# A change to a kernel

A Trainium2 kernel in Tile. Each change is traced through the code before it is run; then its result is given, and at the end why.

## The inputs

From the reference program:

~~~python
D_MODEL = 1024
BATCH = 1
SEQ = 512
DEPTH = 2
N_ATTN_HEADS = 8
HEAD_DIM = D_MODEL // 16
ATTN_DIM = N_ATTN_HEADS * HEAD_DIM
Q_BLOCK = 128
FORGET_BIAS_MEAN = 3.0
POOL_WINDOWS = (2, 4, 8, 16)
N_POOL_GROUPS = len(POOL_WINDOWS)
POOL_GROUP_DIM = D_MODEL // 8
POOL_DIM = N_POOL_GROUPS * POOL_GROUP_DIM
EVEN_IN_DIM = 3 * ATTN_DIM + N_ATTN_HEADS + POOL_DIM
EVEN_MIX_DIM = ATTN_DIM + POOL_DIM
CONV_DIM = D_MODEL
CONV_WIDTH = 31
D_FF = 2816
FFN_CONV_WIDTH = 3
EPS = 1e-6
N_EVEN = (DEPTH + 1) // 2
N_ODD = DEPTH // 2
kernel_name = "fox_pool_conformer_convffn_hybrid"
_drawn_inputs = setup_inputs
def setup_inputs(seed: int = 0) -> dict:
    key = jax.random.key(seed)
    ks = jax.random.split(key, 24)
    nrm = lambda k, shape, s: jax.random.normal(k, shape, jnp.float32) * s
    d = D_MODEL
    return {
        "x": nrm(ks[0], (BATCH, SEQ, d), 1.0),
        "even_norm_g": 1.0 + nrm(ks[1], (N_EVEN, d), 0.05),
        "even_w_in": nrm(ks[2], (N_EVEN, d, EVEN_IN_DIM), d ** -0.5),
        "even_b_f": FORGET_BIAS_MEAN + nrm(ks[3], (N_EVEN, N_ATTN_HEADS), 0.5),
        "even_q_norm_g": 1.0 + nrm(ks[4], (N_EVEN, HEAD_DIM), 0.05),
        "even_k_norm_g": 1.0 + nrm(ks[5], (N_EVEN, HEAD_DIM), 0.05),
        "even_w_pool": nrm(ks[6], (N_EVEN, N_POOL_GROUPS, POOL_GROUP_DIM, POOL_GROUP_DIM), POOL_GROUP_DIM ** -0.5),
        "even_pool_scale": 1.0 + nrm(ks[7], (N_EVEN, POOL_DIM), 0.1),
        "even_w_out": nrm(ks[8], (N_EVEN, EVEN_MIX_DIM, d), EVEN_MIX_DIM ** -0.5),
        "odd_norm_g": 1.0 + nrm(ks[9], (N_ODD, d), 0.05),
        "odd_w_pw1": nrm(ks[10], (N_ODD, d, 2 * CONV_DIM), d ** -0.5),
        "odd_dw_w": nrm(ks[11], (N_ODD, CONV_WIDTH, CONV_DIM), CONV_WIDTH ** -0.5),
        "odd_dw_b": nrm(ks[12], (N_ODD, CONV_DIM), 0.02),
        "odd_ln_g": 1.0 + nrm(ks[13], (N_ODD, CONV_DIM), 0.05),
        "odd_ln_b": nrm(ks[14], (N_ODD, CONV_DIM), 0.02),
        "odd_w_pw2": nrm(ks[15], (N_ODD, CONV_DIM, d), CONV_DIM ** -0.5),
        "ffn_norm_g": 1.0 + nrm(ks[16], (DEPTH, d), 0.05),
        "ffn_w_up": nrm(ks[17], (DEPTH, d, 2 * D_FF), d ** -0.5),
        "ffn_conv_w": nrm(ks[18], (DEPTH, FFN_CONV_WIDTH, 2 * D_FF), FFN_CONV_WIDTH ** -0.5),
        "ffn_conv_b": nrm(ks[19], (DEPTH, 2 * D_FF), 0.02),
        "ffn_w_down": nrm(ks[20], (DEPTH, D_FF, d), D_FF ** -0.5),
    }
def setup_inputs(seed=0):
    import zlib
    import numpy as np
    out = dict(_drawn_inputs(seed))
    spreads = {}
    factors = {'even_q_norm_g': 6.48,
     'even_k_norm_g': 5.615,
     'odd_dw_b': 3.219,
     'odd_ln_b': 6.405,
     'ffn_conv_b': 3.261}
    for name, (base, spread) in spreads.items():
        noise = np.random.default_rng([zlib.crc32(name.encode()), seed]).standard_normal(out[name].shape)
        drawn = base * np.exp(spread * noise) if base else spread * noise
        out[name] = __import__('jax').numpy.asarray(drawn.astype(out[name].dtype))
    for name, factor in factors.items():
        out[name] = (out[name] * factor).astype(out[name].dtype)
    return out
~~~

## The kernel

This version passes the check below. Parts that the changes do not touch are left out, as marked.

~~~python
import itertools
import math
from contextlib import ExitStack
import concourse.bass as bass
import concourse.tile as tile
from concourse import mybir
from concourse._compat import with_exitstack
from concourse.masks import make_identity
F32 = mybir.dt.float32
F32R = mybir.dt.float32r
AF = mybir.ActivationFunctionType
ALU = mybir.AluOpType
AX = mybir.AxisListType
P = 128
T = 512
D = 1024
KT = D // P
H = 8
HD = 64
TC = T // 32
NPAIR = H // 2
QB = T // P
DFF = 2816
FT = DFF // P
CW = 31
ENGINES = {"pe": mybir.EngineType.PE, "v": mybir.EngineType.DVE, "s": mybir.EngineType.Activation,
           "g": mybir.EngineType.Pool, "sp": mybir.EngineType.SP}
WINDOWS = (2, 4, 8, 16)
PAD = 16
EPS = 1e-6
MASKED = -1e30
_COLS = (
# ... lines 33 to 40 left out
NCOL = _n
FIRST = COL["odd_g"]
class Plan:
    def __init__(self, free, slots):
        self.free, self.tasks = dict(free), []
        self.slots = {k: [min(free.values())] * n for k, n in slots.items()}
    def add(self, engine, cost, key, fn, *after, lag=0.0, take=(), give=()):
        self.tasks.append((engine, cost, key, fn, after, lag, take, give))
        return len(self.tasks) - 1
# ... lines 50 to 81 left out
def hybrid_trunk(ctx: ExitStack, tc: tile.TileContext, x, prm, w_qk, w_v, w_f, w_u, w_pool,
                 w_out, w_pw1, w_dw, w_pw2, w_up, w_down, out):
    nc = tc.nc
    V, S, G, PE = nc.vector, nc.scalar, nc.gpsimd, nc.tensor
    cst = ctx.enter_context(tc.tile_pool(name="cst", bufs=1))
    per = ctx.enter_context(tc.tile_pool(name="per", bufs=1))
    wp = ctx.enter_context(tc.tile_pool(name="wp", bufs=3))
    ps = ctx.enter_context(tc.tile_pool(name="ps", bufs=1, space=bass.MemoryType.PSUM))
    BANKS = {"ps": 3, "s": 4, "o": 1}
    def bank(tag="ps"):
        return ps.tile([P, T], F32, tag=tag, name="bank", bufs=BANKS[tag])
    turn = itertools.cycle(["ps", "s", "ps", "s", "ps", "s", "s", "o"])
    pt = cst.tile([P, NCOL], F32, name="pt")
    res = {"x": per.tile([P, KT, T], F32, tag="x", name="xr")}
    def col(name, i=0, n=1):
        c = COL[name] + i
        return pt[:, c:c + n]
    ones_m = cst.tile([P, P], F32, name="ones_m")
    V.memset(ones_m, 1.0 / D)
    eps = cst.tile([P, 1], F32, name="eps")
    V.memset(eps, EPS)
    warm = cst.tile([P, 1], F32, name="warm")
    S.activation(out=warm, in_=eps, func=AF.Copy)
    ident = cst.tile([P, P], F32, name="ident")
    make_identity(nc, ident)
    def load_raw(src, shape):
        raw = wp.tile([P, *shape], F32, tag="wr", name="raw", bufs=3)
        nc.sync.dma_start(out=raw, in_=src)
        return raw
    def w_high(raw, shape):
        wh = wp.tile([P, *shape], F32R, tag="wh", name="wh", bufs=3)
        S.activation(out=wh, in_=raw, func=AF.Copy)
        return wh
    def w_low(raw, wh, shape, on=V):
        wl = wp.tile([P, *shape], F32R, tag="wl", name="wl", bufs=3)
        on.tensor_tensor(out=wl, in0=raw, in1=wh.bitcast(F32), op=ALU.subtract)
        return wl
    def load_parts(raw, shape, on=V):
        wh = w_high(raw, shape)
        return wh, w_low(raw, wh, shape, on)
    def load(src, shape, on=V):
        return load_parts(load_raw(src, shape), shape, on)
    def products(acc, terms, first=True, last=True):
        n = len(terms)
        for i, (ah, al, bh, bl) in enumerate(terms):
            PE.matmul(acc, lhsT=ah, rhs=bh, start=(first and i == 0), stop=False)
            PE.matmul(acc, lhsT=ah, rhs=bl, start=False, stop=False)
            PE.matmul(acc, lhsT=al, rhs=bh, start=False, stop=(last and i == n - 1))
    def split(src, h, l, g=None):
        if g is None:
            S.activation(out=h, in_=src, func=AF.Copy)
            V.tensor_tensor(out=l, in0=src, in1=h.bitcast(F32), op=ALU.subtract)
        else:
            S.activation(out=h, in_=src, func=AF.Identity, scale=g)
            V.scalar_tensor_tensor(out=l, in0=src, scalar=g, in1=h.bitcast(F32),
                                   op0=ALU.mult, op1=ALU.subtract)
    def fold(src, pool):
        t = pool.tile([P, TC, 32], F32, tag="tt", name="fold")
        V.transpose(out=t.rearrange("p a b -> p (a b)"), in_=src)
        return t[:, :, 0:1]
    def unfold(dst, src):
        V.transpose(out=dst.rearrange("p (a b) -> p a b", b=32), in_=src.to_broadcast([P, TC, 32]))
    def inv_sqrt(src, pool, n=TC):
        r = pool.tile([P, 2 * TC, 1], F32, tag="r16", name="r16", bufs=2)[:, 0:n]
        S.activation(out=r, in_=src, func=AF.Sqrt, bias=eps)
        V.reciprocal(out=r, in_=r)
        return r
    class Normed:
        def __init__(self, gname, goff, tmp):
            self.g, self.goff, self.tmp = gname, goff, tmp
            self.h = per.tile([P, KT, T], F32R, tag="xh", name="xh")
            self.l = per.tile([P, KT, T], F32R, tag="xl", name="xl")
            self.s = per.tile([P, T], F32, tag="ssum", name="ssum")
            self.r = per.tile([P, T], F32, tag="rstd", name="rstd")
        def add(self, k):
            split(res["x"][:, k], self.h[:, k], self.l[:, k], col(self.g, self.goff + k))
            if k == 0:
                S.activation(out=self.s, in_=res["x"][:, k], func=AF.Square)
            else:
                sq = self.tmp.tile([P, T], F32, tag="tt", name="sq")
                S.activation(out=sq, in_=res["x"][:, k], func=AF.Square)
                V.tensor_tensor(out=self.s, in0=self.s, in1=sq, op=ALU.add)
        def finish(self):
            ms = bank("o")
            PE.matmul(ms, lhsT=ones_m, rhs=self.s, start=True, stop=True)
            m16 = fold(ms, self.tmp)
            r16 = inv_sqrt(m16, self.tmp)
            unfold(self.r, r16)
            return m16, r16
    def residual(acc, n, nxt):
        xn = res["x"][:, n]
        V.tensor_tensor(out=xn, in0=acc, in1=xn, op=ALU.add)
        if nxt is None:
            nc.sync.dma_start(out=out[:, n], in_=xn)
        else:
            nxt.add(n)
    own = [slice(0, HD), slice(HD, P)]
    def even_layer(next_norm):
        with tc.tile_pool(name="att", bufs=1) as at, tc.tile_pool(name="att2", bufs=2) as a2, \
                tc.tile_pool(name="att4", bufs=4) as a4:
            idle = bank("o")
            for _ in range(11):
                PE.matmul(idle[:, 0:P], lhsT=ones_m, rhs=ones_m, start=True, stop=True)
            nc.sync.dma_start(out=pt[:, :FIRST], in_=prm[:, :FIRST])
            first_w = (w_f, w_qk[4], w_qk[0])
            raws = [wp.tile([P, KT, P], F32, tag="wr", name="raw", bufs=3) for _ in first_w]
            parts = [(wp.tile([P, KT, P], F32R, tag="wh", name="wh", bufs=3),
                      wp.tile([P, KT, P], F32R, tag="wl", name="wl", bufs=3)) for _ in first_w]
            K2 = KT // 2
            nrm = Normed("even_g", 0, a4)
            accs0 = [bank() for _ in first_w]
            nc.sync.dma_start(out=res["x"][:, 0], in_=x[:, 0])
            for k0 in (0, K2):
                half = slice(k0, k0 + K2)
                for raw, w in zip(raws, first_w):
                    nc.sync.dma_start(out=raw[:, half], in_=w[:, half])
                for k in range(k0 + 1, min(k0 + K2 + 1, KT)):
                    nc.sync.dma_start(out=res["x"][:, k], in_=x[:, k])
            nc.sync.dma_start(out=pt[:, FIRST:], in_=prm[:, FIRST:])
            for k in range(KT):
                nrm.add(k)
                if k % K2 == 0:
                    half = slice(k, k + K2)
                    for raw, (wh, wl) in zip(raws, parts):
                        S.activation(out=wh[:, half], in_=raw[:, half], func=AF.Copy)
                        V.tensor_tensor(out=wl[:, half], in0=raw[:, half],
                                        in1=wh[:, half].bitcast(F32), op=ALU.subtract)
                for acc, (wh, wl) in zip(accs0, parts):
                    products(acc, [(wh[:, k], wl[:, k], nrm.h[:, k], nrm.l[:, k])],
                             first=(k == 0), last=(k == KT - 1))
            def steps(acc, wh, wl):
                for k in range(KT):
                    products(acc, [(wh[:, k], wl[:, k], nrm.h[:, k], nrm.l[:, k])],
                             first=(k == 0), last=(k == KT - 1))
                    yield
            def project(wh, wl):
                acc = bank()
                for _ in steps(acc, wh, wl):
                    pass
                return acc
            m16, r16 = nrm.finish()
            eps_x = at.tile([P, TC, 1], F32, name="eps_x")
            V.tensor_scalar(out=eps_x, in0=m16, scalar1=EPS, scalar2=EPS * EPS - EPS,
                            op0=ALU.mult, op1=ALU.add)
            rtok = at.tile([P, QB, 1], F32, name="rtok")
# ... lines 227 to 230 left out
            at.tile([P, 40], F32, name="gap0")
            ones_h = at.tile([P, P], F32, name="ones_h")
# ... lines 233 to 235 left out
            qg8 = at.tile([P, 1], F32, name="qg8")
            V.tensor_scalar(out=qg8, in0=col("q_g"), scalar1=1.0 / math.sqrt(HD), scalar2=None,
                            op0=ALU.mult)
            at.tile([P, 56], F32, name="gap1")
            ident_r = at.tile([P, P], F32R, name="ident_r")
            V.tensor_copy(out=ident_r, in_=ident)
            msk = at.tile([P, P], F32, name="msk")
# ... lines 243 to 245 left out
            msk_r = at.tile([P, P], F32R, name="msk_r")
            V.tensor_copy(out=msk_r, in_=msk)
            oth = [own[1], own[0]]
            qB = [at.tile([P, 2, T], F32R, name=f"qB{i}") for i in range(2)]
            f = at.tile([P, T], F32, tag="k0", name="f")
            V.tensor_tensor(out=f, in0=accs0[0], in1=nrm.r, op=ALU.mult)
            e = at.tile([P, T + 64], F32, tag="u", name="e")[:, 0:T]
# ... lines 253 to 258 left out
            c = at.tile([P, T], F32, tag="mx", name="c")
            V.memset(e, 1.0)
            V.tensor_tensor_scan(out=c, data0=e, data1=f, initial=0.0, op0=ALU.mult, op1=ALU.add)
            ch = at.tile([P, T], F32R, tag="mxh", name="ch")
            cl = at.tile([P, T], F32R, tag="mxl", name="cl")
            split(c, ch, cl)
            ch, cl = ch.bitcast(F32), cl.bitcast(F32)
            def rows_of(out, i):
                t = a4.tile([P, T], F32, tag="tt", name="rows")
                V.tensor_scalar(out=t, in0=ch, scalar1=col("rows", 3 * i),
                                scalar2=col("rows", 3 * i + 2), op0=ALU.mult, op1=ALU.add)
                V.scalar_tensor_tensor(out=out, in0=cl, scalar=col("rows", 3 * i + 1), in1=t,
                                       op0=ALU.mult, op1=ALU.add)
            rows_q = a4.tile([P, T], F32, tag="tt", name="rows_q")
# ... lines 273 to 276 left out
            rows_k = at.tile([P, T], F32, tag="k0", name="rows_k")
            rows_of(rows_k, 1)
            vhl = per.tile([P, KT, T], F32R, tag="x", name="vhl")
            vh, vl = vhl[:, 0:QB], vhl[:, QB:]
            def values():
                accs = [bank(t) for t in ("s",) * 4]
                for j in range(KT // 2):
                    wh, wl = load(w_v[:, 2 * j:2 * j + 2], [2, T])
                    for t in range(QB):
                        tk = slice(t * P, (t + 1) * P)
                        products(accs[t], [(nrm.h[:, k, tk], nrm.l[:, k, tk], wh[:, k - 2 * j],
                                            wl[:, k - 2 * j]) for k in (2 * j, 2 * j + 1)],
                                 first=(j == 0), last=(j == KT // 2 - 1))
                for t in range(QB):
                    split(accs[t], vh[:, t], vl[:, t], rtok[:, t])
            mh = at.tile([P, KT, T], F32R, name="mh")
            ml = at.tile([P, KT, T], F32R, name="ml")
            def square(acc):
                sq = a4.tile([P, T], F32, tag="tt", name="sq")
                S.activation(out=sq, in_=acc, func=AF.Square)
                return sq
            def mean_square(sq):
                ms = bank("o")
                PE.matmul(ms, lhsT=ones_h, rhs=sq, start=True, stop=True)
                return fold(ms, a4)
            def qk_finish(pr, acc_k, acc_q, m_k, m_q):
                m = at.tile([P, 4, TC, 1], F32, tag="m", name="m")[:, 0:2]
                V.tensor_tensor(out=m[:, 0], in0=m_k, in1=eps_x, op=ALU.add)
                V.tensor_tensor(out=m[:, 1], in0=m_q, in1=eps_x, op=ALU.add)
                r = inv_sqrt(m.rearrange("p a b o -> p (a b) o"), a4, 2 * TC)
                nrmd = []
                for i, (acc, g) in enumerate(((acc_k, col("k_g")), (acc_q, qg8))):
                    t = a4.tile([P, T], F32, tag="tt", name="fac")
                    unfold(t, r[:, i * TC:(i + 1) * TC])
                    V.scalar_tensor_tensor(out=t, in0=acc, scalar=g, in1=t, op0=ALU.mult,
                                           op1=ALU.mult)
                    nrmd.append(t)
                    yield
                kn, qn = nrmd
                kA = a2.tile([P, 2, T], F32R, tag="kA", name="kA")
                kB = a2.tile([P, 2, T], F32R, tag="kB", name="kB")
                qA = a2.tile([P, 2, T], F32R, tag="qA", name="qA")
                for b in range(2):
                    o, p = own[b], oth[b]
                    S.activation(out=kA[o, b], in_=kn[o], func=AF.Copy)
                    S.activation(out=qA[o, b], in_=qn[o], func=AF.Copy)
                    S.activation(out=qA[p, b], in_=qn[o], func=AF.Copy)
                    V.tensor_tensor(out=kA[p, b], in0=kn[o], in1=kA[o, b].bitcast(F32),
                                    op=ALU.subtract)
                    V.tensor_tensor(out=qB[pr % 2][o, b], in0=qn[o], in1=qA[o, b].bitcast(F32),
                                    op=ALU.subtract)
                    yield
                    G.tensor_copy(out=kB[o, b], in_=kA[o, b].bitcast(F32))
                    V.tensor_scalar(out=kB[p, b], in0=rows_k[p],
                                    scalar1=col("head", 2 * pr + b)[p], scalar2=None,
                                    op0=ALU.mult)
                    yield
                ready[pr] = kA, kB, qA, qB[pr % 2]
            def pool_mix(g, acc):
                w = WINDOWS[g]
                u = at.tile([P, T + 64], F32, tag="u", name="u")[:, 0:PAD + T]
                G.memset(u[:, 0:PAD], 0.0)
                V.tensor_tensor(out=u[:, PAD:], in0=acc, in1=nrm.r, op=ALU.mult)
                yield
                cur, sh = u, 1
                while sh < w:
                    nx = a2.tile([P, PAD + T], F32, tag="us", name="us")
# ... lines 344 to 349 left out
                mx = at.tile([P, T], F32, tag="mx", name="mx")
# ... lines 351 to 357 left out
                xh = at.tile([P, T], F32R, tag="mxh", name="mxh")
                xl = at.tile([P, T], F32R, tag="mxl", name="mxl")
                split(mx, xh, xl)
                wh, wl = load(w_pool[:, g], [P])
                for _ in range(4):
                    yield
                acc = bank()
                products(acc, [(wh, wl, xh, xl)])
                split(acc, mh[:, NPAIR + g], ml[:, NPAIR + g], col("pool_scale", g))
            def out_step(job, k, first, last):
                acc, wh, wl = job
                products(acc, [(wh[:, k], wl[:, k], mh[:, k], ml[:, k])], first, last)
            ready, started, did = {}, [], []
            EARLY = [(n, k) for k in (4, 5, 0, 1, 6, 2) for n in range(2)]
            EARLY += [(2, k) for k in (4, 5, 6, 0, 1, 2, 7)]
            jobs = [("k", 2), ("q", 2), ("u", 0), ("k", 3), ("q", 3), ("u", 1), ("u", 2),
                    ("u", 3)]
            source = {"k": lambda i: w_qk[4 + i], "q": lambda i: w_qk[i], "u": lambda i: w_u[i]}
            def fill():
                def fetch(n):
                    return load(source[jobs[n][0]](jobs[n][1]), [KT, P], G)
                later = [(1, finish1)]
                acc, sq, ms = {}, {}, {}
                w = fetch(0)
                for n, (kind, i) in enumerate(jobs):
                    nxt_w = fetch(n + 1) if n + 1 < len(jobs) else None
                    acc[kind] = bank()
                    for _ in steps(acc[kind], *w):
                        yield
                        later = [(t - 1, f) for t, f in later
                                 if t > 1 or next(f, later) is not later]
                    w = nxt_w
                    if kind == "u":
                        later.append((1, pool_mix(i, acc["u"])))
                        continue
                    sq[kind] = square(acc[kind])
                    def stats(kind=kind, i=i, got=dict(acc), sq=sq[kind]):
                        ms[kind] = mean_square(sq)
                        yield
                        if kind == "q":
                            yield from qk_finish(i, got["k"], got["q"], ms["k"], ms["q"])
                    later.append((3, stats()))
                for n, k in EARLY:
                    if n == 2 and later:
                        for _, f in later:
                            for _ in f:
                                yield
                        later = []
                    if n == len(started):
                        started.append((bank(), *load(w_out[n], [KT, P], G)))
                        did.append([])
                    out_step(started[n], k, not did[n], False)
                    did[n].append(k)
                    yield
                    later = [(t - 1, f) for t, f in later
                             if t > 1 or next(f, later) is not later]
                for _, f in later:
                    for _ in f:
                        yield
            m_k, m_q = mean_square(square(accs0[1])), mean_square(square(accs0[2]))
            for _ in qk_finish(0, accs0[1], accs0[2], m_k, m_q):
                pass
            values()
            accs1 = [project(*load(source[t](1), [KT, P])) for t in "kq"]
            m_k, m_q = mean_square(square(accs1[0])), mean_square(square(accs1[1]))
            finish1 = qk_finish(1, accs1[0], accs1[1], m_k, m_q)
            def logits(pr, b, qb):
                kA, kB, qA, qb_ = ready[pr]
                n = (qb + 1) * P
                tk = slice(qb * P, n)
                s = bank("s")
                sn = s[:, 0:n]
                PE.matmul(sn, lhsT=qA[:, b, tk], rhs=kA[:, b, 0:n], start=True, stop=False)
                PE.matmul(sn, lhsT=qb_[:, b, tk], rhs=kB[:, b, 0:n], start=False, stop=False)
                PE.matmul(s[:, tk], lhsT=ident_r, rhs=msk_r, start=False, stop=True)
                nm = a4.tile([P, 1], F32, tag="nm", name="nm")
                V.tensor_reduce(out=nm, in_=sn, axis=AX.X, op=ALU.max, negate=True)
                p = a4.tile([P, T], F32, tag="p", name="p", bufs=3)
                z = a4.tile([P, 1], F32, tag="z", name="z")
                S.activation(out=p[:, 0:n], in_=sn, func=AF.Exp, bias=nm, accum_out=z)
                V.reciprocal(out=z, in_=z)
                V.tensor_scalar(out=p[:, 0:n], in0=p[:, 0:n], scalar1=z, scalar2=None,
                                op0=ALU.mult)
                return p
            def turned(p, qb, ph, pl):
                pT = bank("s")
                for j in range(qb + 1):
                    PE.transpose(pT[:, j * P:(j + 1) * P], p[:, j * P:(j + 1) * P], ident)
                at_ = slice(qb, 4 * qb + 1, 3)
                with tc.high_priority():
                    split(pT[:, 0:(qb + 1) * P].rearrange("p (j q) -> p j q", q=P), ph[:, at_],
                          pl[:, at_])
            def weighted(pr, b, ph, pl):
                acc = bank("o")
                vc = slice(pr * P, (pr + 1) * P)
                for j in range(QB):
                    blk = slice(4 * j, 3 * j + QB)
                    products(acc[:, j * P:T], [(vh[:, j, vc], vl[:, j, vc], ph[:, blk], pl[:, blk])],
                             first=(j == 0), last=(j == QB - 1))
                split(acc[own[b]], mh[own[b], pr], ml[own[b], pr])
            PACE = 2.3
# ... lines 459 to 461 left out
            with tc.manual_schedule(engines={mybir.EngineType.PE}):
                pend = [logits(*items[0]), logits(*items[1])]
                after = None
                for i, (pr, b, qb) in enumerate(items):
                    if qb == QB - 1:
                        ph = at.tile([P, 13, P], F32R, tag="ph", name="ph")
                        pl = at.tile([P, 13, P], F32R, tag="pl", name="pl")
                    ahead = items[min(i + 2, len(items) - 1)]
                    while done < PACE * (i + 1) or ahead[0] not in ready:
                        done += 1
                        if next(fl, 0) == 0:
                            break
                    if i + 2 < len(items):
                        pend.append(logits(*ahead))
                    if after is not None:
                        weighted(*after)
                        after = None
                    turned(pend.pop(0), qb, ph, pl)
                    if qb == 0:
                        after = pr, b, ph, pl
                weighted(*after)
                for _ in fl:
                    pass
            res["x"] = per.tile([P, KT, T], F32, tag="x", name="xr")
            for k in range(KT):
                nc.sync.dma_start(out=res["x"][:, k], in_=x[:, k])
            nxt = next_norm()
            for n in range(KT):
                job = started[n] if n < len(started) else (bank(next(turn)),
                                                    *load(w_out[n], [KT, P]))
                done_k = did[n] if n < len(did) else []
                order = [k for k in (4, 5, 6, 0, 1, 2, 7, 3) if k not in done_k]
                for k in order:
                    out_step(job, k, not done_k and k == order[0], k == order[-1])
                residual(job[0], n, nxt)
            nxt.finish()
            return nxt
    FOURS = (0, 2, 1, 5, 3, 4, 5, 5)
    ON_G = (14, 11, 10, 9, 8, 5, 3, 2)
    APART = (0, 1, 2, 4, 5, 6, 7)
    ON_PE = 4
    def odd_layer(nrm, next_norm):
        with tc.tile_pool(name="cnv", bufs=1) as cv, tc.tile_pool(name="cnv2", bufs=2) as c2, \
                tc.tile_pool(name="cnv4", bufs=4) as c4, \
                tc.tile_pool(name="cnv6", bufs=6) as c6, \
                tc.tile_pool(name="cnvd", bufs=2, space=bass.MemoryType.DRAM) as dr:
            v = cv.tile([P, KT, T], F32, name="v")
            ones_t = cv.tile([P, P], F32R, name="ones_t")
            w4 = cv.tile([P, KT * 32], F32, name="w4")
            nc.sync.dma_start(out=w4, in_=w_dw)
            eye = cv.tile([P, 2, 32], F32, name="eye")[:, 0:1]
# ... lines 513 to 515 left out
            stack = [cv.tile([P, 4, CW + T], F32, name=f"stack{i}") for i in range(2)]
            for st in stack:
                G.memset(st[:, :, 0:CW], 0.0)
            sv = cv.tile([P, T], F32, name="sv")
            sq = cv.tile([P, T], F32, name="sqs")
            mus = cv.tile([P, T], F32, name="mus")
            rs = cv.tile([P, T], F32, name="rs")
            zh = cv.tile([P, KT, T], F32R, name="zh")
            dg = cv.tile([P, sum(FOURS), 4, 32], F32, tag="zl", name="dg")
# ... lines 525 to 530 left out
                                    in0=eye.to_broadcast([P, n, 32]),
                                    in1=wi.to_broadcast([P, n, 32]), op=ALU.mult)
            V.memset(rs[:, 0:P], -1.0 / P)
            V.tensor_copy(out=ones_t, in_=rs[:, 0:P])
            v0, v0h, v0l = mus, zh[:, KT - 2], zh[:, KT - 1]
            plan = Plan({"pe": 0.0, "v": -4.0, "s": -4.0, "g": -4.0, "sp": -12.0},
                        {"raw": 3, "wh": 3, "wl": 3, "ps": 3, "s": 4, "o": 1, "a": 2, "tt": 2,
                         "u": 4, "d": 2, "stack0": 1, "stack1": 1, "y2": 2, "tap": 6})
            add = plan.add
            r_known = add(None, 0.0, 0.0, None, lag=5.0)
            squares, gemms = {}, []
            def conv(i, pivot, sums):
                mine = {}
                s0, s1 = 4 * FOURS[i], 4 * FOURS[i] + ON_G[i]
                y = v[:, i]
                def wcol(s):
                    return col("dw_w", i * CW + CW - 1 - s)
                def shifted(s):
                    return mine["u"][:, CW - s:CW - s + T]
                def gemm(j):
                    tag = ("ps", "ps", "ps", "o")[(2 * i + j) % 4]
                    def raw():
                        mine["raw", j] = load_raw(w_pw1[2 * i + j], [KT, P])
                    def high():
                        mine["wh", j] = w_high(mine["raw", j], [KT, P])
                    def low():
                        mine["wl", j] = w_low(mine["raw", j], mine["wh", j], [KT, P])
                    def mm():
                        mine["acc", j] = bank(tag)
                        wh, wl = mine["wh", j], mine["wl", j]
                        products(mine["acc", j], [(wh[:, k], wl[:, k], nrm.h[:, k], nrm.l[:, k])
                                                  for k in range(KT)])
                    key = i + 0.4 * j
                    t = add("sp", 1.0, key - 9.0, raw, lag=3.3, take=["raw"])
                    t = add("s", 1.05, key - 9.0, high, t, take=["wh"])
                    t = add("v", 1.25, key - 9.0, low, t, take=["wl"], give=["raw"])
                    gemms.append(add("pe", 5.44, key - 6.2, mm, t, take=[tag], give=["wh", "wl"]))
                    return gemms[-1], tag
                def times_r(j):
                    mine["g", j] = c2.tile([P, T], F32, tag="tt", name="ab") if j else \
                        mine["acc", 0]
                    V.tensor_tensor(out=mine["g", j], in0=mine["acc", j], in1=nrm.r, op=ALU.mult)
                def sigmoid():
                    S.activation(out=mine["g", 1], in_=mine["g", 1], func=AF.Sigmoid)
                def zeros():
                    mine["u"] = c4.tile([P, CW + T], F32, tag="u", name="u")
                    G.memset(mine["u"][:, 0:CW], 0.0)
                def gated():
                    V.tensor_tensor(out=mine["u"][:, CW:], in0=mine["g", 0], in1=mine["g", 1],
                                    op=ALU.mult)
# ... lines 581 to 587 left out
                def spill():
                    mine["d"] = dr.tile([P, 3 + T], F32, tag="d", name="d")
                    nc.sync.dma_start(out=mine["d"], in_=mine["u"][:, CW - 3:])
                def fetch(n):
                    nc.sync.dma_start(out=stack[i % 2][fourth[n], :, CW:],
                                      in_=mine["d"][:, 3 - n:3 - n + T].rearrange(
                                          "(g c) t -> c g t", c=32))
                def mean(n):
                    if n == 0:
                        mine["c"] = bank("s")
                    PE.matmul(mine["c"], lhsT=ones_t, rhs=(v0h, v0l)[n], start=(n == 0), stop=False)
                def four(m):
                    for g in range(4):
                        PE.matmul(mine["c"][fourth[g]], lhsT=dg[:, sum(FOURS[:i]) + m, g],
                                  rhs=stack[i % 2][:, g, CW - 4 * m:CW - 4 * m + T],
                                  start=False, stop=(m == FOURS[i] - 1))
# ... lines 604 to 617 left out
                def begin_g():
                    mine["y2"] = c2.tile([P, T], F32, tag="y2", name="y2")
                    S.activation(out=mine["y2"], in_=shifted(s0), func=AF.Identity,
                                 scale=wcol(s0), bias=col("dw_b", i))
                def tap_s(s):
                    mine[s] = c6.tile([P, T], F32, tag="tap", name="tap")
                    S.activation(out=mine[s], in_=shifted(s), func=AF.Identity, scale=wcol(s))
                def tap_g(s):
                    G.tensor_tensor(out=mine["y2"], in0=mine["y2"], in1=mine[s], op=ALU.add)
# ... lines 627 to 631 left out
                def begin_v(s):
                    mine["e"] = bank("s")
                    S.activation(out=mine["e"], in_=shifted(s), func=AF.Identity, scale=wcol(s))
                def tap_v(s):
                    acc = mine["e" if i in APART else "c"]
                    V.scalar_tensor_tensor(out=acc, in0=shifted(s), scalar=wcol(s), in1=acc,
                                           op0=ALU.mult, op1=ALU.add)
# ... lines 639 to 646 left out
                add(None, 0.0, 0.0, None, *used, give=["u"])
                def total(out, acc, y2):
                    V.tensor_tensor(out=out, in0=mine[acc], in1=y2, op=ALU.add)
                def square():
                    squares[i] = c2.tile([P, T], F32, tag="a", name="sq")
                    S.activation(out=squares[i], in_=y, func=AF.Square)
# ... lines 653 to 671 left out
                def high():
                    S.activation(out=v0h, in_=v0, func=AF.Copy)
                def low():
                    V.tensor_tensor(out=v0l, in0=v0, in1=v0h.bitcast(F32), op=ALU.subtract)
                def first_mean():
                    mine["c"] = bank("s")
                    PE.matmul(mine["c"], lhsT=ones_t, rhs=v0h, start=True, stop=False)
                    PE.matmul(mine["c"], lhsT=ones_t, rhs=v0l, start=False, stop=True)
# ... lines 680 to 692 left out
            ms = {}
            def summed(name, tag, what, first, last):
                if first:
                    ms[name] = bank(tag)
                PE.matmul(ms[name], lhsT=ones_m, rhs=what(), start=first, stop=last)
# ... lines 698 to 714 left out
            zl = cv.tile([P, KT, T], F32R, tag="zl", name="zl")
            def less_mean(k):
                V.tensor_tensor(out=v[:, k], in0=v[:, k], in1=mus, op=ALU.subtract)
            def parts_of(k):
                y, g, b = v[:, k], col("ln_g", k), col("ln_b", k)
                V.tensor_tensor(out=y, in0=y, in1=rs, op=ALU.mult)
                S.activation(out=zh[:, k], in_=y, func=AF.Silu, scale=g, bias=b)
                S.activation(out=y, in_=y, func=AF.Silu, scale=g, bias=b)
            def low_part(k):
                V.tensor_tensor(out=zl[:, k], in0=v[:, k], in1=zh[:, k].bitcast(F32),
                                op=ALU.subtract)
            with tc.manual_schedule(engines={ENGINES["v"]}):
                mu16 = fold(mu, c2)
                var = cv.tile([P, TC, 1], F32, name="var")
# ... lines 729 to 733 left out
                less_mean(0)
                r16 = inv_sqrt(var, c2)
                unfold(rs, r16)
                parts_of(0)
                for k in range(1, KT):
# ... lines 739 to 743 left out
                low_part(KT - 1)
            nxt = next_norm()
            K2 = KT // 2
            def half(n, k0):
                w = load(w_pw2[n:n + 2, :, k0:k0 + K2].rearrange("n p k c -> p n k c"), [2, K2, P])
                return [[(w[0][:, i, k], w[1][:, i, k], zh[:, k0 + k], zl[:, k0 + k])
                         for k in range(K2)] for i in range(2)]
            terms = half(0, 0) + half(2, 0) + half(4, 0)
            accs = [bank(t) for t in ("ps", "ps", "s", "s", "s", "s")]
            for _ in range(20):
                PE.matmul(accs[0][:, 0:P], lhsT=ones_m, rhs=squares[KT - 1][:, 0:P], start=True,
                          stop=True)
            for k in range(K2):
                for n in range(6):
                    ah, al, bh, _ = terms[n][k]
                    PE.matmul(accs[n], lhsT=ah, rhs=bh, start=(k == 0), stop=False)
                    PE.matmul(accs[n], lhsT=al, rhs=bh, start=False, stop=False)
                for n in range(6):
                    ah, _, _, bl = terms[n][k]
                    PE.matmul(accs[n], lhsT=ah, rhs=bl, start=False, stop=False)
            for n in (0, 2, 4):
                terms = half(n, K2)
                for i in range(2):
                    products(accs[n + i], terms[i], first=False)
                    residual(accs[n + i], n + i, nxt)
            for n in (6, 7):
                wh, wl = load(w_pw2[n], [KT, P])
                acc = bank("ps")
                products(acc, [(wh[:, k], wl[:, k], zh[:, k], zl[:, k]) for k in range(KT)])
                residual(acc, n, nxt)
            nxt.finish()
            return nxt
    FAST = tuple(range(6))
    USED = (0, 6, 6, 6)
    HT = T // 2
    halves = [slice(0, HT), slice(HT, T)]
    def ffn(layer, nrm, next_norm):
        with tc.tile_pool(name="ffn", bufs=1) as fp:
            ah = fp.tile([P, FT, T], F32R, name="ah")
            al = fp.tile([P, FT, T], F32R, name="al")
            with tc.tile_pool(name="ffn2", bufs=2) as f2:
                up(layer, nrm, ah, al, f2)
            with tc.tile_pool(name="ffnt", bufs=1) as ft:
                return down(layer, ah, al, ft, next_norm)
    def up(layer, nrm, ah, al, f2):
        for i in range(FT):
            ys = []
            for j in range(2):
                wh, wl = load(w_up[layer, 2 * i + j], [KT, P])
                acc = bank(next(turn))
                products(acc, [(wh[:, k], wl[:, k], nrm.h[:, k], nrm.l[:, k])
                               for k in range(KT)])
                ct = layer * 2 * FT + j * FT + i
                u = f2.tile([P, T], F32, tag="tt", name="u")
                V.tensor_tensor(out=u, in0=acc, in1=nrm.r, op=ALU.mult)
                y = f2.tile([P, T], F32, tag=f"y{j}", name="y")
                S.activation(out=y, in_=u, func=AF.Identity, scale=col("cv_w", 3 * ct + 2),
                             bias=col("cv_b", ct))
                for s in (1, 2):
                    V.scalar_tensor_tensor(out=y[:, s:], in0=u[:, 0:T - s],
                                           scalar=col("cv_w", 3 * ct + 2 - s), in1=y[:, s:],
                                           op0=ALU.mult, op1=ALU.add)
                ys.append(y)
            S.activation(out=ys[0], in_=ys[0], func=AF.Silu)
            V.tensor_tensor(out=ys[0], in0=ys[0], in1=ys[1], op=ALU.mult)
            split(ys[0], ah[:, i], al[:, i])
    def down(layer, ah, al, ft, next_norm):
        near = [per.tile([P, 4, 4, HT], F32R, tag=t, name=f"t_{t}") for t in ("xh", "xl")]
        far = [ft.tile([P, 2, 4, HT], F32R, name=f"t_far{i}") for i in range(2)]
        parts_of = [[t[:, f] for t in near] if f < 4 else [t[:, f - 4] for t in far]
                    for f in range(len(FAST))]
        def differences(f):
            k = 2 * FAST[f]
            r = ft.tile([P, 6, HT], F32, tag="r", name="r")
            flat = r.rearrange("p a t -> p (a t)")
            V.tensor_tensor(out=flat[:, 0:2 * T].rearrange("p (k t) -> p k t", k=2),
                            in0=ah[:, k:k + 2].bitcast(F32), in1=al[:, k:k + 2].bitcast(F32),
                            op=ALU.add)
            V.tensor_tensor(out=r[:, 4:6], in0=r[:, 0:1].to_broadcast([P, 2, HT]), in1=r[:, 1:3],
                            op=ALU.subtract)
            V.tensor_tensor(out=r[:, 2], in0=r[:, 2], in1=r[:, 4], op=ALU.subtract)
            V.tensor_tensor(out=r[:, 3], in0=r[:, 3], in1=r[:, 2], op=ALU.subtract)
            split(r[:, 2:6], *parts_of[f])
        def fast(p, f, o, e, first_e, last_e):
            j = FAST[f]
            raw = wp.tile([P, 8, P], F32, tag="wr", name="raw", bufs=3)
            nc.sync.dma_start(out=raw[:, 0:4].rearrange("p (n k) c -> p n k c", n=2),
                              in_=w_down[layer, 2 * p:2 * p + 2, :, 2 * j:2 * j + 2].rearrange(
                                  "n p k c -> p n k c"))
            V.tensor_tensor(out=raw[:, 4:6], in0=raw[:, 0:1].to_broadcast([P, 2, P]),
                            in1=raw[:, 1:3], op=ALU.add)
            V.tensor_tensor(out=raw[:, 6], in0=raw[:, 4], in1=raw[:, 2], op=ALU.add)
            V.tensor_tensor(out=raw[:, 7], in0=raw[:, 6], in1=raw[:, 3], op=ALU.add)
            wh, wl = load_parts(raw[:, 1:8], [7, P])
            th, tl = parts_of[f]
            def b(k, half):
                return ah[:, 2 * j + k, halves[half]], al[:, 2 * j + k, halves[half]]
            def t(i):
                return th[:, i], tl[:, i]
            for i, (bh, bl), acc, half in (
                    (1, b(0, 1), e[0], 0), (5, t(0), e[0], 1), (3, t(2), e[1], 0),
                    (4, t(3), e[1], 1), (6, b(1, 0), o[1], 0), (2, b(1, 1), o[1], 1),
                    (0, t(1), o[0], 1)):
                products(acc[:, halves[half]], [(wh[:, i], wl[:, i], bh, bl)],
                         first_e and i in (1, 3), last_e and i in (5, 4))
        def plain(p, ks, o, first, last):
            for n in range(2):
                w = load(w_down[layer, 2 * p + n][:, ks[0]:ks[-1] + 1], [len(ks), P])
                products(o[n], [(w[0][:, i], w[1][:, i], ah[:, k], al[:, k])
                                for i, k in enumerate(ks)], first, last)
        def combine(p, e):
            x0, x1 = res["x"][:, 2 * p], res["x"][:, 2 * p + 1]
            r = ft.tile([P, 6, HT], F32, tag="r", name="qd")
            q, d = r[:, 0:2].rearrange("p a t -> p (a t)"), r[:, 2:4]
            S.activation(out=q[:, halves[0]], in_=e[0][:, halves[0]], func=AF.Copy)
            V.tensor_tensor(out=q[:, halves[1]], in0=e[0][:, halves[1]], in1=q[:, halves[0]],
                            op=ALU.subtract)
# ... lines 861 to 868 left out
            V.tensor_tensor(out=x0h, in0=x0h, in1=d[:, 1:2].to_broadcast([P, 2, HT]), op=ALU.add)
            V.tensor_tensor(out=x0[:, halves[0]], in0=e[1][:, halves[0]], in1=x0[:, halves[0]],
                            op=ALU.add)
        nxt = None
        for p in range(KT // 2):
            o = [bank(next(turn)) for _ in range(2)]
            use = list(range(USED[p]))
            e = [bank(next(turn)) for _ in use[:2]]
            ks = list(range(2 * len(use), FT))
            cuts = ((0, 4, 8, 12, 16, 19, 22), (0, 4, 8, 10), (0, 2, 10), (0, 2, 10))[p]
            blocks = [ks[a:b] for a, b in zip(cuts, cuts[1:])]
            for i, ks in enumerate(blocks[:-1]):
                plain(p, ks, o, i == 0, False)
                if p == 0:
                    differences(i)
            if p == 0:
                differences(len(blocks) - 1)
            for f in use:
                fast(p, f, o, e, f == 0, f == use[-1])
                if p == KT // 2 - 1 and f == 3:
                    nxt = next_norm and next_norm()
                    for n in range(2 * p if nxt else 0):
                        nxt.add(n)
            if use:
                combine(p, e)
            plain(p, blocks[-1], o, False, True)
            for n in range(2 * p, 2 * p + 2):
                xn = res["x"][:, n]
                V.tensor_tensor(out=xn, in0=o[n % 2], in1=xn, op=ALU.add)
                if next_norm is None:
                    nc.sync.dma_start(out=out[:, n], in_=xn)
                elif nxt is not None:
                    nxt.add(n)
        if nxt is not None:
            nxt.finish()
        return nxt
    tmp = ctx.enter_context(tc.tile_pool(name="tmp", bufs=2))
    n1 = even_layer(lambda: Normed("ffn_g", 0, tmp))
    n2 = ffn(0, n1, lambda: Normed("odd_g", 0, tmp))
    n3 = odd_layer(n2, lambda: Normed("ffn_g", KT, tmp))
    ffn(1, n3, None)
def _tiles(w, order=None):
    k, n = w.shape
    t = w.reshape(k // P, P, n // P, P).transpose(2, 1, 0, 3)
    return t if order is None else t[order]
def _columns(v):
    return v.reshape(-1, P).T
def kernel(**inputs):
# ... lines 917 to 921 left out
    A = H * HD
# ... lines 923 to 933 left out
    prm = {
        "even_g": _columns(a["even_norm_g"]), "odd_g": _columns(a["odd_norm_g"]),
        "ffn_g": _columns(a["ffn_norm_g"]),
        "q_g": np.concatenate([a["even_q_norm_g"][0]] * 2)[:, None],
        "k_g": np.concatenate([a["even_k_norm_g"][0]] * 2)[:, None],
        "b_f": b_f, "pool_scale": _columns(a["even_pool_scale"]),
        "dw_b": _columns(a["odd_dw_b"]), "ln_g": _columns(a["odd_ln_g"]),
# ... lines 941 to 960 left out
        "w_out": _tiles(a["even_w_out"][0]),
# ... lines 962 to 964 left out
        "w_up": np.stack([_tiles(w, fpairs) for w in a["ffn_w_up"]]),
# ... lines 966 to 969 left out
    for name, arr in arrays.items():
        arr = np.ascontiguousarray(arr)
        given[f"in_{name}"] = arr
        args.append(nc.dram_tensor(f"in_{name}", arr.shape, mybir.dt.from_np(arr.dtype),
                                   kind="ExternalInput").ap())
    args.append(nc.dram_tensor("out_0", (P, KT, T), F32, kind="ExternalOutput").ap())
# ... lines 976 to 981 left out
~~~

## The check

Each version is built for the chip and then run in the instruction-level simulator with its race detector on. The run must end, and the outputs must be finite and agree with the reference within bounds. A version can fail by a data race, a semaphore race, a deadlock, NaN or inf, wrong values, a read of memory that it has not written, or a refusal by the build. The simulator fills memory that was never written with NaN and refuses most reads of bytes that still belong to an earlier tile. Tile gives a tile its slot at its first write; tiles of one tag take their slots in the order in which the code first writes them, while other ready work may be reordered; a deadlock over slots is found when the kernel is built.

## Change 1, to the kernel above

~~~diff
--- before.py
+++ after.py
@@ -161,10 +161,12 @@
                 sq = self.tmp.tile([P, T], F32, tag="tt", name="sq")
                 S.activation(out=sq, in_=res["x"][:, k], func=AF.Square)
                 V.tensor_tensor(out=self.s, in0=self.s, in1=sq, op=ALU.add)
+        def total(self):
+            self.ms = bank("o")
+            PE.matmul(self.ms, lhsT=ones_m, rhs=self.s, start=True, stop=True)
         def finish(self):
-            ms = bank("o")
-            PE.matmul(ms, lhsT=ones_m, rhs=self.s, start=True, stop=True)
-            m16 = fold(ms, self.tmp)
+            self.total()
+            m16 = fold(self.ms, self.tmp)
             r16 = inv_sqrt(m16, self.tmp)
             unfold(self.r, r16)
             return m16, r16
@@ -368,10 +370,10 @@
                 acc, wh, wl = job
                 products(acc, [(wh[:, k], wl[:, k], mh[:, k], ml[:, k])], first, last)
             ready, started, did = {}, [], []
-            EARLY = [(n, k) for k in (4, 5, 0, 1, 6, 2) for n in range(2)]
-            EARLY += [(2, k) for k in (4, 5, 6, 0, 1, 2, 7)]
-            jobs = [("k", 2), ("q", 2), ("u", 0), ("k", 3), ("q", 3), ("u", 1), ("u", 2),
-                    ("u", 3)]
+            EARLY = [(n, k) for k in (7, 6, 0, 1, 5, 2) for n in range(2)]
+            EARLY += [(2, k) for k in (7, 6, 5, 0, 1, 2, 4)]
+            jobs = [("k", 2), ("q", 2), ("u", 3), ("k", 3), ("q", 3), ("u", 2), ("u", 1),
+                    ("u", 0)]
             source = {"k": lambda i: w_qk[4 + i], "q": lambda i: w_qk[i], "u": lambda i: w_u[i]}
             def fill():
                 def fetch(n):
@@ -397,6 +399,7 @@
                         if kind == "q":
                             yield from qk_finish(i, got["k"], got["q"], ms["k"], ms["q"])
                     later.append((3, stats()))
+                w = [load(w_out[0], [KT, P], G)]
                 for n, k in EARLY:
                     if n == 2 and later:
                         for _, f in later:
@@ -404,8 +407,11 @@
                                 yield
                         later = []
                     if n == len(started):
-                        started.append((bank(), *load(w_out[n], [KT, P], G)))
+                        started.append((bank(), *(w.pop() if n < 2 else load_parts(raw, [KT, P]))))
                         did.append([])
+                        if n == 0:
+                            w.append(load(w_out[1], [KT, P], G))
+                            raw = load_raw(w_out[2], [KT, P])
                     out_step(started[n], k, not did[n], False)
                     did[n].append(k)
                     yield
@@ -482,19 +488,23 @@
                 weighted(*after)
                 for _ in fl:
                     pass
+            raws = [load_raw(w_out[3], [KT, P])]
             res["x"] = per.tile([P, KT, T], F32, tag="x", name="xr")
             for k in range(KT):
                 nc.sync.dma_start(out=res["x"][:, k], in_=x[:, k])
+                if k in (1, 3):
+                    raws.append(load_raw(w_out[len(raws) + 3], [KT, P]))
             nxt = next_norm()
             for n in range(KT):
-                job = started[n] if n < len(started) else (bank(next(turn)),
-                                                    *load(w_out[n], [KT, P]))
+                if n >= len(started):
+                    raw = raws.pop(0) if raws else load_raw(w_out[n], [KT, P])
+                    started.append((bank(next(turn)), *load_parts(raw, [KT, P])))
+                job = started[n]
                 done_k = did[n] if n < len(did) else []
-                order = [k for k in (4, 5, 6, 0, 1, 2, 7, 3) if k not in done_k]
+                order = [k for k in (7, 6, 5, 0, 1, 2, 4, 3) if k not in done_k]
                 for k in order:
                     out_step(job, k, not done_k and k == order[0], k == order[-1])
                 residual(job[0], n, nxt)
-            nxt.finish()
             return nxt
     FOURS = (0, 2, 1, 5, 3, 4, 5, 5)
     ON_G = (14, 11, 10, 9, 8, 5, 3, 2)
@@ -537,8 +547,21 @@
                         {"raw": 3, "wh": 3, "wl": 3, "ps": 3, "s": 4, "o": 1, "a": 2, "tt": 2,
                          "u": 4, "d": 2, "stack0": 1, "stack1": 1, "y2": 2, "tap": 6})
             add = plan.add
-            r_known = add(None, 0.0, 0.0, None, lag=5.0)
-            squares, gemms = {}, []
+            squares, gemms, norm16 = {}, [], {}
+            def root(first):
+                if first:
+                    norm16["r"] = nrm.tmp.tile([P, 2 * TC, 1], F32, tag="r16", name="r16",
+                                               bufs=2)[:, 0:TC]
+                    S.activation(out=norm16["r"], in_=norm16["m"], func=AF.Sqrt, bias=eps)
+                else:
+                    V.reciprocal(out=norm16["r"], in_=norm16["r"])
+                    unfold(nrm.r, norm16["r"])
+            t = add(None, 0.0, 0.0, None, lag=4.9)
+            t = add("pe", 0.9, -6.0, nrm.total, t, take=["o"])
+            t = add("v", 0.75, -9.0, lambda: norm16.update(m=fold(nrm.ms, nrm.tmp)), t,
+                    give=["o"])
+            t = add("s", 0.4, -9.0, lambda: root(True), t)
+            r_known = add("v", 1.0, -9.0, lambda: root(False), t)
             def conv(i, pivot, sums):
                 mine = {}
                 s0, s1 = 4 * FOURS[i], 4 * FOURS[i] + ON_G[i]
@@ -771,7 +794,6 @@
                 acc = bank("ps")
                 products(acc, [(wh[:, k], wl[:, k], zh[:, k], zl[:, k]) for k in range(KT)])
                 residual(acc, n, nxt)
-            nxt.finish()
             return nxt
     FAST = tuple(range(6))
     USED = (0, 6, 6, 6)
@@ -786,13 +808,19 @@
             with tc.tile_pool(name="ffnt", bufs=1) as ft:
                 return down(layer, ah, al, ft, next_norm)
     def up(layer, nrm, ah, al, f2):
+        def projected(n):
+            wh, wl = load(w_up[layer, n], [KT, P])
+            acc = bank(next(turn))
+            products(acc, [(wh[:, k], wl[:, k], nrm.h[:, k], nrm.l[:, k]) for k in range(KT)])
+            return acc
+        with tc.manual_schedule(engines={mybir.EngineType.PE}):
+            early = [projected(0)]
+            nrm.finish()
+            early.append(projected(1))
         for i in range(FT):
             ys = []
             for j in range(2):
-                wh, wl = load(w_up[layer, 2 * i + j], [KT, P])
-                acc = bank(next(turn))
-                products(acc, [(wh[:, k], wl[:, k], nrm.h[:, k], nrm.l[:, k])
-                               for k in range(KT)])
+                acc = early.pop(0) if early else projected(2 * i + j)
                 ct = layer * 2 * FT + j * FT + i
                 u = f2.tile([P, T], F32, tag="tt", name="u")
                 V.tensor_tensor(out=u, in0=acc, in1=nrm.r, op=ALU.mult)
@@ -875,7 +903,8 @@
             use = list(range(USED[p]))
             e = [bank(next(turn)) for _ in use[:2]]
             ks = list(range(2 * len(use), FT))
-            cuts = ((0, 4, 8, 12, 16, 19, 22), (0, 4, 8, 10), (0, 2, 10), (0, 2, 10))[p]
+            cuts = ((0, 4, 8, 12, 16, 19, 22), (0, 4, 8, 10), (0, 4, 8, 10),
+                    (0, 4, 10))[p]
             blocks = [ks[a:b] for a, b in zip(cuts, cuts[1:])]
             for i, ks in enumerate(blocks[:-1]):
                 plain(p, ks, o, i == 0, False)
@@ -899,8 +928,6 @@
                     nc.sync.dma_start(out=out[:, n], in_=xn)
                 elif nxt is not None:
                     nxt.add(n)
-        if nxt is not None:
-            nxt.finish()
         return nxt
     tmp = ctx.enter_context(tc.tile_pool(name="tmp", bufs=2))
     n1 = even_layer(lambda: Normed("ffn_g", 0, tmp))
~~~

### Trace

1. The hunks, in order.
   - `Normed`: the ones-matmul moves into `total`, which keeps `self.ms = bank("o")`. `finish` calls `total`.
   - Even layer: pool job order and `EARLY` are reversed to start at k=7. `w_out[1]` and the raw tile of `w_out[2]` are loaded earlier (tags `wr`, `wh`, `wl`, 3 slots each).
   - Even tail: `w_out[3..5]` raw loads come earlier, the `order` list is new, and `nxt.finish()` is gone.
   - Odd layer: the norm is finished by plan tasks using bank tag `o`, the `tmp` pool tag `tt` and `r16`. The closing `nxt.finish()` is gone.
   - `up`: `projected(n)` is new. Under a manual PE schedule come `projected(0)`, `nrm.finish()`, `projected(1)`, with banks from `turn` and `o`.
   - `down`: `cuts` change for p=2 and p=3, and `finish` is gone.

2. Early reads of `mh`. `split(acc, mh[:, NPAIR + g], ...)` puts group g at k = 4+g. The jobs now run u3, u2, u1, u0, so k=7 and k=6 are written first. Does k=5 come too early? It first appears at `EARLY` step 9. `pool_mix(1)` is appended after job 6 and advances once per step, through 8 steps of job 7 and then the first of `EARLY`. Window 4 needs fewer shifts than window 8, which held this place before. k=4 is read only in the n=2 list, after `if n == 2 and later:` has drained every generator. Some `pool_mix` lines are left out, but a late write cannot come from the drained part. k=3 is left for the tail. The tail order has the same eight values, so each k is used once.

3. Weights in `fill`. `w = [load(w_out[0], ...)]`, then `w.pop()` at n=0, append `w_out[1]`, pop at n=1; n=2 takes `raw`. Every name is set before it is used. Could the `wh` slots jam? `w_out[0]` and `w_out[1]` hold two of three until the tail; any remaining `w_pool` tile takes the third and frees it at its own `products`. All of those precede `load_parts(raw, ...)` for n=2, because of the drain. The `wr` slot held by `w_out[2]` leaves two for the pool weights. No cycle.

4. Tail raws. `raws` holds w_out[3], then at k=1 len 1+3=4, at k=3 len 2+3=5. Pops at n=3, 4, 5 receive 3, 4, 5 and then `load_raw(w_out[n])`. Three `wr` slots cover these, and the copies into `wh` wait only for started jobs 0, 1, 2, whose last matmuls need no raw. The indices match.

5. Odd layer norm. n2 is not finished in `down`; the plan adds `nrm.total`, the fold, `root(True)` and `root(False)`. `take=["o"]` and `give=["o"]` bracket the bank, and `r_known` is now the unfold task. `m` is set by the fold task before `root(True)`, and `r` before `root(False)`. `r16` is a [P, TC, 1] slice, and the fold result `t[:, :, 0:1]` has the same shape. `nrm.s` is complete after the adds of `down`. The plan's issue lines are left out; the printed dependencies are in order.

6. `cuts` in `down`. For p=2, `ks = range(12, 22)` has 10 entries: (0,4,8,10) covers them. For p=3, (0,4,10) gives blocks of 4 and 6. `plain` loads [len(ks), P], at most 6 by 128. All k are covered, with `first` at i==0 and `last` on the closing block.

7. `up`, the bank order. The new code takes `acc = bank(next(turn))` for `projected(0)`, then `finish` takes `bank("o")`. `BANKS` gives `o` a single buffer. Which tag does `turn` yield at that moment? The cycle has positions 0..7: ps, s, ps, s, ps, s, s, o.
   - Even layer: `EARLY` names n = 0, 1, 2, started with `bank()`, which is `ps` and does not advance `turn`. The tail starts n = 3..7, five takes. Count 5.
   - `up` of layer 0: `projected(0)` is at position 5, `s`. `finish` takes `o` freely. `projected(1)` is at position 6, `s`. The next, at position 7, is `o`, after the `ms` of `finish`, whose reader `fold` needs nothing from that accumulator. Layer 0 is sound.
   - `up` of layer 0 in full: 22 rounds of 2, both early ones included, 44 takes. Count 49.
   - `down` of layer 0: `o` takes 2 for each of four p, 8 in all. `e` takes `use[:2]`: 0 for p=0 (USED[0]=0) and 2 for each of p=1, 2, 3, so 6. Count 63.
   - Odd layer: the printed code names tags outright (`("ps", "ps", "ps", "o")[...]`, `bank("s")`, `("ps", "ps", "s", ...)`, `bank("ps")`). No printed line advances `turn`. Count 63.
   - 63 mod 8 = 7: position 7 is `o`.

8. So in `up(1, n3, ...)` the tile of `projected(0)` holds the only `o` bank. Who releases it? Its only reader is `V.tensor_tensor(out=u, in0=acc, in1=nrm.r, op=ALU.mult)` in round i=0. That line reads `nrm.r`, written by `unfold(self.r, r16)` in `finish`. `r16` comes from `fold(self.ms, ...)`, and `self.ms` is the matmul into `bank("o")`. That matmul needs the slot held by `projected(0)`. The ring is: `ms` waits for the release of acc 0, acc 0 for its reader u, u for `nrm.r`, and `nrm.r` for `ms`.

9. Can the ring be broken by reordering? Tiles of one tag get their slots in the order of first write in the code: acc 0 at its first `products` matmul, `ms` after it. The manual schedule on PE fixes the same order. Could `nrm.r` have been written elsewhere for n3? The `finish` at the end of `odd_layer` is removed, and the plan's `root` works on `nrm` of the odd layer, n2, not on `nxt`. Could u read an older `rstd` tile? It names `nrm.r` of n3 itself, so the read depends on that unfold. In the version before, `finish` ran in `odd_layer`, so position 7 at the start of `up` was harmless.

10. The unseen lines: an additional `next(turn)` in the left-out parts of `combine` or the odd layer would shift the count. `combine` works in SBUF from `e`, and the omitted stretches of the odd layer sit among explicit tags. Nothing printed suggests one.

11. Weighing. Steps 2 to 6 leave no fault standing. Step 8 gives a wait cycle over the single `o` slot that holds on every schedule and does not rest on data. The forecast is that the build finds a deadlock over slots, at the first projection of the second FFN, before any simulation starts.

Verdict before the run: it deadlocks (chance of passing: 4 in 100).

### Result

The version deadlocked.

~~~text
DeadlockException: Deadlock detected!
Tile bank_6433 (needed by I-6434, InstMatmult from kernel.py::166) is waiting for a slot of tag 'o' of pool 'ps' (bufs=1); all of that tag's slots are held by bank_6408.
Tile wh_6647 (needed by I-6648, InstActivation from kernel.py::113) is waiting for a slot of tag 'wh' (without tag= or offset=, a tile's tag is its name) of pool 'wp' (bufs=3); all of that tag's slots are held by wh_6443, wh_6528, wh_6606.
Tile raw_6760 (needed by I-6761, InstDMACopy from kernel.py::109) is waiting for a slot of tag 'wr' of pool 'wp' (bufs=3); all of that tag's slots are held by raw_6645, raw_6682, raw_6723.
If the tiles on a line above must be live at the same time, raise bufs= for their tag or give some of them another tag.
  line 1003, in kernel: with tile.TileContext(nc) as tc:
~~~

## Trying a fix

Step 8 found the ring. `bank_6433` is the `ms` of `nrm.finish()` in `up(1, n3, ...)`, its writer I-6434 is line 166, and `bank_6408` is the accumulator of `projected(0)`. The `wh` and `wr` lines follow from the stall. That first accumulator needs a tag other than `o`.

~~~diff
--- before.py
+++ after.py
@@ -809,11 +809,11 @@
                 return down(layer, ah, al, ft, next_norm)
     def up(layer, nrm, ah, al, f2):
-        def projected(n):
+        def projected(n, tag=None):
             wh, wl = load(w_up[layer, n], [KT, P])
-            acc = bank(next(turn))
+            acc = bank(tag or next(turn))
             products(acc, [(wh[:, k], wl[:, k], nrm.h[:, k], nrm.l[:, k]) for k in range(KT)])
             return acc
         with tc.manual_schedule(engines={mybir.EngineType.PE}):
-            early = [projected(0)]
+            early = [projected(0, "s")]
             nrm.finish()
             early.append(projected(1))
~~~

With the accumulator of `projected(0)` always in `s`, `ms` can take `o` and `nrm.r` no longer waits on its own reader. One take fewer per `up` moves the rotation: `projected(1)` stands at positions 5 and 6, both `s`, and the first `o` follows `finish`. Any four consecutive takes in `down` still fit 3 `ps`, 4 `s` and 1 `o`. A value or scheduling fault hidden by the failed build remains possible, but the printed code shows none. Chance of passing: 88 in 100.

The patched version passed the check.

The pass confirms that an `s` accumulator ahead of `finish` removes the deadlock; the patched version was not run on a chip. The patch keeps `projected(0)` ahead of `finish`, as the change placed it. The forecast's positions 5 and 6 assume that no left-out line advances `turn`; the repair of `projected(0)` does not rest on that count.

## Why change 1 failed

Slots of one tag go out in the order of first writes in the code, and a slot stays held until the last access to its tile has finished; the stated check gives the order, and `BANKS` gives `o` one buffer. An early tile must therefore not hold the slot on which its own reader depends. Before the change, `nxt.finish()` ran in `odd_layer`, so the same entry of `turn` did no harm.

On a chip. The build stops while the instructions are being ordered, so no program exists and nothing reaches a chip.

The trace in hindsight. The forecast was right. Steps 7 and 8 decided it, and both hold on a recount.

Step 2 is false in "k=4 is read only in the n=2 list". The tail's `order` also reads k=4 for n = 0 and 1, whose `EARLY` entries lack it, and for n = 3 to 7. Those reads come after `fill` is drained, so the finding stands.

Step 2 (`pool_mix`), step 5 (the plan's issue) and step 10 (`combine`, odd layer) leaned on left-out lines. The message, blocked on tag `o`, fits the count of step 7; the pass of the patched version speaks for steps 2 and 5.

To carry over. When work is moved ahead of a step that takes a slot, find the tag of each tile that the work still holds at that step. Where the tag comes from a shared rotating cycle, count the takes up to every call, not just the first. There is a deadlock if earlier tiles hold every slot of the step's tag and none of them can be released until that step has run; one reader that waits for the step is enough to keep a tile held.
